# A change to a kernel

A Trainium2 kernel in Tile. Each change is traced through the code before it is run; then its result is given, and at the end why.

## The inputs

From the reference program:

~~~python
D_MODEL = 2048
BATCH = 1
SEQ = 256
DEPTH = 1
DEC_BATCH = 8
DEC_SEQ = 8
PAST_LEN = 2048
PAGE_SIZE = 128
MIX_WIDTH = D_MODEL
M_WIDTH = MIX_WIDTH // 2
M_HEADS = 4
M_DH = M_WIDTH // M_HEADS
G_WIDTH = MIX_WIDTH // 2
G_HEADS = 4
G_DK = G_WIDTH // 2 // G_HEADS
G_DV = G_WIDTH // G_HEADS
G_LOWRANK = 16
GLA_NORMALIZER = 16.0
D_FF = 11 * D_MODEL // 4
CONV_W = 3
CHUNK = 128
EPS = 1e-6
NEG_BIG = -1e30
kernel_name = "hybrid_mlstm_gla_convffn_step"
_drawn_inputs = setup_inputs
def setup_inputs(seed: int = 0) -> dict:
    key = jax.random.key(seed)
    ks = jax.random.split(key, 32)
    n_in = sum(_in_sizes())
    nrm = jax.random.normal
    f32 = jnp.float32
    return {
        "x_prompt": nrm(ks[0], (BATCH, SEQ, D_MODEL), f32),
        "x_sample": nrm(ks[1], (DEC_BATCH, DEC_SEQ, D_MODEL), f32),
        "state_mlstm_C": 0.05 * nrm(ks[2], (DEPTH, DEC_BATCH, M_HEADS, M_DH, M_DH), f32),
        "state_mlstm_n": 0.05 * nrm(ks[3], (DEPTH, DEC_BATCH, M_HEADS, M_DH), f32),
        "state_mlstm_m": nrm(ks[4], (DEPTH, DEC_BATCH, M_HEADS), f32),
        "state_gla_S": 0.05 * nrm(ks[5], (DEPTH, DEC_BATCH, G_HEADS, G_DK, G_DV), f32),
        "state_ffn_conv": nrm(ks[6], (DEPTH, DEC_BATCH, CONV_W - 1, D_FF), f32),
        "w_in": nrm(ks[7], (DEPTH, D_MODEL, n_in), f32) * D_MODEL ** -0.5,
        "mlstm_i_bias": 0.1 * nrm(ks[8], (DEPTH, M_HEADS), f32),
        "mlstm_f_bias": 3.0 + 0.5 * nrm(ks[9], (DEPTH, M_HEADS), f32),
        "gla_alpha_up": nrm(ks[10], (DEPTH, G_LOWRANK, G_HEADS * G_DK), f32) * G_LOWRANK ** -0.5,
        "gla_alpha_bias": 0.01 * nrm(ks[11], (DEPTH, G_HEADS * G_DK), f32),
        "mlstm_head_norm_w": 1.0 + 0.05 * nrm(ks[12], (DEPTH, M_WIDTH), f32),
        "gla_head_norm_w": 1.0 + 0.05 * nrm(ks[13], (DEPTH, G_WIDTH), f32),
        "w_branch_a": nrm(ks[14], (DEPTH, M_WIDTH, D_MODEL), f32) * M_WIDTH ** -0.5,
        "w_branch_b": nrm(ks[15], (DEPTH, G_WIDTH, D_MODEL), f32) * G_WIDTH ** -0.5,
        "w_out": nrm(ks[16], (DEPTH, D_MODEL, D_MODEL), f32) * D_MODEL ** -0.5,
        "norm_mix_w": 1.0 + 0.05 * nrm(ks[17], (DEPTH, D_MODEL), f32),
        "norm_ffn_w": 1.0 + 0.05 * nrm(ks[18], (DEPTH, D_MODEL), f32),
        "ffn_w_up": nrm(ks[19], (DEPTH, D_MODEL, D_FF), f32) * D_MODEL ** -0.5,
        "ffn_w_gate": nrm(ks[20], (DEPTH, D_MODEL, D_FF), f32) * D_MODEL ** -0.5,
        "ffn_conv_w": nrm(ks[21], (DEPTH, CONV_W, D_FF), f32) * CONV_W ** -0.5,
        "ffn_conv_b": 0.01 * nrm(ks[22], (DEPTH, D_FF), f32),
        "ffn_w_down": nrm(ks[23], (DEPTH, D_FF, D_MODEL), f32) * D_FF ** -0.5,
        "final_norm_w": 1.0 + 0.05 * nrm(ks[24], (D_MODEL,), f32),
    }
def setup_inputs(seed=0):
    import zlib
    import numpy as np
    out = dict(_drawn_inputs(seed))
    spreads = {}
    factors = {'gla_alpha_bias': 8.0,
     'mlstm_head_norm_w': 3.758,
     'gla_head_norm_w': 3.235,
     'ffn_conv_b': 8.0}
    for name, (base, spread) in spreads.items():
        noise = np.random.default_rng([zlib.crc32(name.encode()), seed]).standard_normal(out[name].shape)
        drawn = base * np.exp(spread * noise) if base else spread * noise
        out[name] = __import__('jax').numpy.asarray(drawn.astype(out[name].dtype))
    for name, factor in factors.items():
        out[name] = (out[name] * factor).astype(out[name].dtype)
    return out
~~~

## The kernel

This version passes the check below. Parts that the changes do not touch are left out, as marked.

~~~python
from contextlib import ExitStack
import concourse.bass as bass
import concourse.tile as tile
from concourse import mybir
from concourse.masks import make_identity
from concourse._compat import with_exitstack
F32 = mybir.dt.float32
F32R = mybir.dt.float32r
U8 = mybir.dt.uint8
AF = mybir.ActivationFunctionType
ALU = mybir.AluOpType
PSUM = bass.MemoryType.PSUM
P = 128
DM = 2048
NK = DM // P
T = 256
B = 8
S = 8
NS = B * S
N = T + NS
H = 4
DH = 256
DK = 128
DV = 256
DFF = 5632
NF = DFF // P
EPS = 1e-6
RAW = 4
NWARM = 8
BIG = 3.0e38
C_MQ, C_MK, C_MV, C_MO = 0, 1024, 2048, 3072
C_MI, C_MF = 4096, 4100
C_GQ, C_GK, C_GV, C_GR = 4104, 4616, 5128, 6152
C_AL, C_GA, C_GB = 7176, 7192, 9240
TOK = ((0, 128), (128, 128), (256, 64))
@with_exitstack
def step_kernel(ctx: ExitStack, tc: tile.TileContext, a: dict):
    nc = tc.nc
    cp = ctx.enter_context(tc.tile_pool(name="cp", bufs=1))
    tmps = ctx.enter_context(tc.tile_pool(name="tmps", bufs=8))
    ring = ctx.enter_context(tc.tile_pool(name="ring", bufs=3))
    ps = ctx.enter_context(tc.tile_pool(name="ps", bufs=4, space=PSUM))
    def big():
        return ps.tile([P, 512], F32, tag="big", name="big")
    def mx(name="mx"):
        return ps.tile([P, 512], F32, tag="mx", name=name)
    def tmp(name):
        return tmps.tile([P, N], F32, tag="tmp", name=name)
    w_in = a["w_in"][0]
    def weights(src, kc, mc, halves=1, tiles=None):
        raw = ring.tile([P, kc, mc * P], F32, tag="raw", name="raw", bufs=RAW)
        nc.sync.dma_start(raw, src.rearrange("(k p) c -> p k c", p=P))
        hi, lo = tiles or [ring.tile([P, kc, mc * P], F32R, tag=t, name=t, bufs=3) for t in ("wh", "wl")]
        for i in range(halves):
            ks = slice(i * kc // halves, (i + 1) * kc // halves)
            nc.scalar.activation(hi[:, ks], raw[:, ks], AF.Copy)
            nc.vector.tensor_tensor(lo[:, ks], raw[:, ks], hi[:, ks].bitcast(F32), op=ALU.subtract)
        return hi, lo
    def mm3(out, wh, wl, xh, xl, first, last):
        head = nc.tensor.matmul(out, wh, xh, start=first, stop=False)
        nc.tensor.matmul(out, wh, xl, start=False, stop=False)
        nc.tensor.matmul(out, wl, xh, start=False, stop=last)
        return head
    def part_product(out, w, c0, k0, nk, xh, xl, parts=None):
        kc = min(4, nk - k0)
        hi, lo = parts or weights(w[k0 * P:(k0 + kc) * P, c0:c0 + 256], kc, 2)
        for m in range(2):
            for kk in range(kc):
                k = k0 + kk
                head = mm3(out[m][:, :N], hi[:, kk, m * P:(m + 1) * P], lo[:, kk, m * P:(m + 1) * P],
                           xh[k], xl[k], k == 0, k == nk - 1)
        return head
    def product(w, c0, rows, xh, xl, heads=None):
        out = [big(), big()]
        for k0 in range(0, rows // P, 4):
            head = part_product(out, w, c0, k0, rows // P, xh, xl)
            if heads is not None:
                heads.append(head)
        return out
    ident = cp.tile([P, P], F32, name="ident")
    make_identity(nc, ident)
    ones = cp.tile([P, P], F32, name="ones")
    nc.vector.memset(ones, 1.0)
    onesr = cp.tile([P, P], F32R, name="onesr")
    nc.vector.memset(onesr.bitcast(F32), 1.0)
    epsc = cp.tile([P, 1], F32, name="epsc")
    nc.gpsimd.memset(epsc, EPS)
    onec = cp.tile([P, 1], F32, name="onec")
    nc.vector.memset(onec, 1.0)
    mhalf = cp.tile([P, 3], F32, name="mhalf")
    nc.gpsimd.memset(mhalf, -0.5)
    warm = cp.tile([P, 1], F32, name="warm")
    nc.scalar.activation(warm, onec, AF.Copy)
    def warmup(n):
        pw = mx("mx0")
        for _ in range(n):
            nc.tensor.matmul(pw[:, 0:P], ones, ones, start=True, stop=True)
    vecT = cp.tile([P, 52], F32, name="vecT")
    cwT = cp.tile([P, 2, 88], F32, name="cwT")
    rstd_bc = cp.tile([P, N], F32, name="rstd_bc")
    ibias = cp.tile([P, 1], F32, name="ibias")
    dram = ctx.enter_context(tc.tile_pool(name="dram", bufs=1, space=bass.MemoryType.DRAM))
    xT_d = [dram.tile([P, 4, N], F32, name=f"xTd{c}") for c in range(4)]
    def pool(name, bufs, side=None):
        p = tc.tile_pool(name=name, bufs=bufs, side=side, reuse_waits="tile")
        return p, p.__enter__()
    h_pool, hp = pool("hp", 1, "right")
    hH = [hp.tile([P, N], F32R, name=f"hH{k}") for k in range(NK)]
    hL = [hp.tile([P, N], F32R, name=f"hL{k}") for k in range(NK)]
    mg_pool, mg = pool("mg", 1)
    def evac_scaled(dst, pt, scale):
        nc.vector.scalar_tensor_tensor(dst, pt[:, :N], scale, rstd_bc, op0=ALU.mult, op1=ALU.mult)
    with tc.tile_pool(name="st", bufs=1) as st:
        vrow = st.tile([P, 3, P], F32, name="vrow")
        nmr = st.tile([16, P], F32, name="nmr")
        nc.scalar.dma_start(nmr, a["norm_mix_w"].rearrange("o (k p) -> (o k) p", p=P))
        nmw = st.tile([P, 16], F32, name="nmw")
        xn = st.tile([P, 3, DM], F32, name="xn")
        xT = [st.tile([P, 4, N], F32, name=f"xT{c}") for c in range(4)]
        gq_ps = [big(), big()]
        gk_ps = [big(), big()]
        gb5 = mg.tile([P, 5, N], F32, name="gb5")
        alup = mg.tile([P, 512], F32R, name="alup")
        alur = gb5.rearrange("p h n -> p (h n)")[:, 0:512]
        nc.gpsimd.memset(alur, 0.0)
        def x_load(c0, c1):
            nc.sync.dma_start(xn[0:64, 2, c0:c1], a["x_sample"].rearrange("b t c -> (b t) c")[:, c0:c1])
            nc.sync.dma_start(xn[:, 0:2, c0:c1], a["x_prompt"][0].rearrange("(b p) c -> p b c", p=P)[:, :, c0:c1])
        def w_tiles():
            return [ring.tile([P, 4, 256], F32, tag="raw", name="raw", bufs=RAW)] +                    [ring.tile([P, 4, 256], F32R, tag=t, name=t, bufs=3) for t in ("wh", "wl")]
        def w_fetch(w, c0, c, k0=0, k1=4):
            return nc.sync.dma_start(w[0][:, k0:k1], w_in[(4 * c + k0) * P:(4 * c + k1) * P, c0:c0 + 256]
                              .rearrange("(k p) c -> p k c", p=P))
        def w_split(w, ks):
            raw, hi, lo = (t[:, ks] for t in w)
            nc.scalar.activation(hi, raw, AF.Copy)
            nc.vector.tensor_tensor(lo, raw, hi.bitcast(F32), op=ALU.subtract)
        def x_turns(ks):
            pts = [mx("mx2") for _ in ks]
            for js in ((0, 1), (2,)):
                for k, pt in zip(ks, pts):
                    for j in js:
                        nc.tensor.transpose(pt[:, j * P:(j + 1) * P], xn[:, j, k * P:(k + 1) * P], ident)
            return pts
        def x_hi(k, pt):
            nc.scalar.activation(hH[k], pt[:, :N], AF.Copy, scale=nmw[:, k:k + 1])
        def x_lo(k, pt):
            nc.vector.scalar_tensor_tensor(hL[k], pt[:, :N], nmw[:, k:k + 1], hH[k].bitcast(F32),
                                           op0=ALU.mult, op1=ALU.subtract)
        def x_keep(k, pt):
            nc.vector.tensor_copy(xT[k // 4][:, k % 4], pt[:, :N])
        def rows(out, w, k):
            for m in range(2):
                mm3(out[m][:, :N], w[1][:, k % 4, m * P:(m + 1) * P], w[2][:, k % 4, m * P:(m + 1) * P],
                    hH[k], hL[k], k == 0, k == NK - 1)
        with tc.manual_schedule(engines={nc.tensor.engine, nc.scalar.engine, nc.vector.engine, nc.sync.engine}):
# ... lines 157 to 187 left out
            sums = st.tile([P, 3, 3], F32, name="sums")
            nc.vector.memset(sums, DM / 3.0)
            junk = st.tile([P, DM // 2], F32, name="junk")
            def x_squares(c):
                c0, c1 = ((0, 512), (512, 1536), (1536, 2048))[c]
                for j, (t0, tn) in enumerate(TOK):
                    nc.scalar.activation(junk[:tn, 0:c1 - c0], xn[:tn, j, c0:c1], AF.Square,
                                         accum_out=sums[:tn, j, c:c + 1])
            for c in range(4):
# ... lines 197 to 206 left out
                for k in range(4):
# ... lines 208 to 212 left out
                    if c < 3 and n < 2:
# ... lines 214 to 219 left out
                        elif n == 0:
                            w_split(nq, slice(0, 4))
                            if c == 2:
                                x_squares(2)
                                rs = mg.tile([P, 5], F32, name="rs")
                                nc.vector.tensor_reduce(rs[:, 0:3], sums, axis=mybir.AxisListType.X, op=ALU.add)
                                nc.vector.tensor_scalar(rs[:, 0:3], rs[:, 0:3], 1.0 / DM, EPS, op0=ALU.mult, op1=ALU.add)
                                with tc.high_priority():
                                    nc.gpsimd.tensor_tensor(rs[:, 0:3], rs[:, 0:3], mhalf, op=ALU.pow)
                    if c == 0:
# ... lines 230 to 235 left out
                if c < 3:
# ... lines 237 to 239 left out
                    else:
                        lh = [st.tile([P, P], F32, name=f"lh{j}") for j in range(3)]
# ... lines 242 to 248 left out
            gq, gk = (mg.tile([P, 2, N], F32, tag=t, name=t) for t in ("gq", "gk"))
# ... lines 250 to 254 left out
            nc.vector.tensor_tensor(alup[96:128], alur[96:128], alup[96:128].bitcast(F32), op=ALU.subtract)
        with tc.issue_after(spread.ins):
            for c in range(4):
                nc.gpsimd.dma_start(xT_d[c], xT[c])
        with tc.issue_after(last_fetch.ins):
            nc.sync.dma_start(ibias[0:4], a["mlstm_i_bias"].rearrange("o h -> h o"))
            nc.sync.dma_start(ibias[32:36], a["mlstm_f_bias"].rearrange("o h -> h o"))
# ... lines 262 to 278 left out
    def cw(j, c):
        return cwT[:, j // 2, (j % 2) * 44 + c:(j % 2) * 44 + c + 1]
    rows_d = dram.tile([4, 456], F32, name="rows")
    v_d = [dram.tile([P, 4, 256], F32, name=f"vd{i}") for i in range(8)]
    rs_d = dram.tile([64, 1], F32, name="rsd")
    hn_d = [dram.tile([P, 4, 160], F32, name=f"hn{i}") for i in range(8)]
    with tc.tile_pool(name="mc", bufs=1, reuse_waits="tile") as mc, \
            tc.tile_pool(name="wk", bufs=2, reuse_waits="tile") as wk:
        def w320(name):
            return wk.tile([P, N], F32, tag="w320", name=name, bufs=8)
        def srows(t):
            return t.rearrange("p (q y) -> p q y", q=4)[:, :, 0:16].rearrange("p q (g t) -> p g q t", t=S)
        segmask = mg.tile([P, N], F32, name="segmask")
        nc.gpsimd.memset(segmask, 1.0)
        nc.gpsimd.memset(segmask[:, 0:1], 0.0)
        nc.gpsimd.memset(segmask[:, T:].rearrange("p (b t) -> p b t", t=S)[:, :, 0:1], 0.0)
        segneg = w320("segneg")[0:4]
        nc.gpsimd.tensor_scalar(segneg, segmask[0:4], 1.0, BIG, op0=ALU.subtract, op1=ALU.mult)
        pmask = mc.tile([P, 448], F32, name="pmask")
        nc.gpsimd.memset(pmask, 0.0)
# ... lines 299 to 309 left out
        i16 = mc.tile([P, 16], F32, name="i16")
        nc.gpsimd.memset(i16, 1.0)
        nc.gpsimd.affine_select(i16, i16, pattern=[[-S, 16]], compare_op=ALU.is_ge, fill=0.0, base=0,
                                channel_multiplier=1)
        nc.gpsimd.affine_select(i16, i16, pattern=[[S, 16]], compare_op=ALU.is_ge, fill=0.0, base=S - 1,
                                channel_multiplier=-1)
        nc.gpsimd.tensor_tensor(i16[:, 0:8], i16[:, 0:8], i16[:, 8:16], op=ALU.add)
        bm = mc.tile([P, 4], F32, name="bm")
        nc.gpsimd.tensor_tensor(bm, i16[:, 0:4], i16[:, 4:8], op=ALU.add)
        qz = mc.tile([P, 2, 272], F32, name="qz")
        nc.gpsimd.memset(qz, 0.0)
        qzv = qz.rearrange("p d (g x) -> p d g x", x=136)[:, :, :, 0:128].rearrange("p d g (q y) -> p d g q y", y=32)
        lvl = {}
        lvl_f = w320("lvl_f")[:, 0:64]
        for h in (64, 32, 16, 8, 4, 2, 1):
            nb = 64 // h
            lv3 = lvl_f.rearrange("p (b t) -> p b t", t=h)
            nc.gpsimd.memset(lvl_f, 1.0)
            nc.gpsimd.affine_select(lv3, lv3, pattern=[[-2 * h, nb], [0, h]], compare_op=ALU.is_ge, fill=0.0,
                                    base=0, channel_multiplier=1)
            nc.gpsimd.affine_select(lv3, lv3, pattern=[[2 * h, nb], [0, h]], compare_op=ALU.is_ge, fill=0.0,
                                    base=h - 1, channel_multiplier=-1)
            m8 = mg.tile([P, 2, 64], U8, name=f"lvl{h}")
            nc.gpsimd.tensor_copy(m8[:, 0], lvl_f)
            nc.gpsimd.tensor_copy(m8[:, 1], lvl_f)
            lvl[h] = m8
        dg8 = mg.tile([P, 2, P], U8, name="dg8")
        nc.gpsimd.tensor_copy(dg8[:, 0], ident)
        nc.gpsimd.tensor_copy(dg8[:, 1], ident)
        galS = mc.tile([P, N], F32R, name="galS")
        mp9 = mc.tile([4, 9], F32, name="mp9")
        nc.gpsimd.memset(mp9[:, 0:1], 0.0)
        nc.gpsimd.dma_start(mp9[:, 1:9], a["state_mlstm_m"][0].rearrange("b h -> h b"))
        nc.gpsimd.dma_start(rs_d, rs[0:64, 2:3])
        for r in range(4):
            nc.gpsimd.dma_start(rs[32 * r:32 * r + 32, 3:5], rs_d.rearrange("(g x) o -> x (g o)", g=2))
        n0r = w320("n0r")[0:32, 0:DH]
        nc.gpsimd.dma_start(n0r, a["state_mlstm_n"][0].rearrange("b h d -> (b h) d"))
        graw = ring.tile([P, NK, 24], F32, tag="raw", name="graw", bufs=RAW)
        wv = w_in.rearrange("(k p) c -> p k c", p=P)
        nc.gpsimd.dma_start(graw[:, :, 0:8], wv[:, :, C_MI:C_MI + 8])
        nc.gpsimd.dma_start(graw[:, :, 8:24], wv[:, :, C_AL:C_AL + 16])
        pg = big()
        for k0 in range(0, NK, 8):
            raw = graw[:, k0:k0 + 8]
            wg = ring.tile([P, 8, P], F32R, tag="wh", name="wh", bufs=3)
            nc.gpsimd.memset(wg.bitcast(F32), 0.0)
            for r, d, e, n in ((0, 0, 64, 4), (4, 32, 96, 4), (8, 16, 48, 16)):
                nc.scalar.activation(wg[:, :, d:d + n], raw[:, :, r:r + n], AF.Copy)
                nc.vector.tensor_tensor(wg[:, :, e:e + n], raw[:, :, r:r + n], wg[:, :, d:d + n].bitcast(F32),
                                        op=ALU.subtract)
            for kk in range(8):
                k = k0 + kk
                nc.tensor.matmul(pg[:, :N], wg[:, kk], hH[k], start=(k == 0), stop=False)
                nc.tensor.matmul(pg[:, :N], wg[:, kk], hL[k], start=False, stop=(k == NK - 1))
        galT = mg.tile([P, N], F32, name="galT")
        nc.vector.tensor_tensor(galT, pg[:, :N], rstd_bc, op=ALU.mult)
        nc.scalar.activation(galS[0:64], galT[0:64], AF.Copy)
        nc.scalar.activation(galS[96:128], galT[0:32], AF.Copy)
        nc.vector.tensor_tensor(galS[64:96], galT[0:32], galS[0:32].bitcast(F32), op=ALU.subtract)
        fr = w320("fr")[32:36]
        nc.vector.scalar_tensor_tensor(fr, galT[32:36], ibias[32:36], galT[96:100], op0=ALU.add, op1=ALU.add)
        ir = w320("ir")[0:4]
        nc.vector.tensor_tensor(ir, galT[0:4], galT[64:68], op=ALU.add)
        nc.gpsimd.memset(gb5[:, 4], 0.0)
        er = gb5[32:36, 4]
        nc.vector.scalar_tensor_tensor(er, fr, -1.0, fr, op0=ALU.mult, op1=ALU.min)
        gb, gx = [], []
        for h in range(H):
            pz = mx("mx10")
            nc.tensor.matmul(pz[:, :N], alup[:, h * P:(h + 1) * P], galS, start=True, stop=True)
            xb = w320("xb")
            nc.vector.tensor_scalar(xb, pz[:, :N], abias[:, h:h + 1], None, op0=ALU.add)
            gb.append(gb5[:, h])
            nc.vector.scalar_tensor_tensor(gb[h], xb, -1.0, xb, op0=ALU.mult, op1=ALU.min)
            gx.append(xb)
        gw = mc.tile([96, N], F32, name="gw")
        me = mc.tile([4, 9], F32, name="me")
        cols = mc.tile([P, 3, 96], F32, name="cols")
        n0T = mc.tile([P, 2, 32], F32, name="n0T")
        def decays():
            nc.scalar.activation(gb5, gb5, AF.Exp)
            nc.scalar.activation(gb5, gb5, AF.Ln, bias=onec)
            for h in range(H):
                nc.vector.scalar_tensor_tensor(gx[h], gx[h], 0.0, gb[h], op0=ALU.min, op1=ALU.subtract)
                nc.vector.tensor_tensor_scan(gb[h], segmask, gx[h], initial=0.0, op0=ALU.mult, op1=ALU.add)
            nc.vector.scalar_tensor_tensor(fr, fr, 0.0, er, op0=ALU.min, op1=ALU.subtract)
            br = w320("br")
            nc.vector.tensor_tensor_scan(br[32:36], segmask[32:36], fr, initial=0.0, op0=ALU.mult, op1=ALU.add)
            nc.vector.tensor_copy(br[0:4], br[32:36])
            b4 = br[0:4]
            nc.gpsimd.memset(gw, 0.0)
            nc.vector.scalar_tensor_tensor(gw[0:4], ir, ibias[0:4], b4, op0=ALU.add, op1=ALU.subtract)
            gm = w320("gm")[0:4]
            nc.vector.tensor_copy(gm, gw[0:4])
            gms = gm[:, T:].rearrange("p (b t) -> p b t", t=S)
            nc.vector.tensor_tensor(gm[:, 0:1], gm[:, 0:1], mp9[:, 0:1], op=ALU.max)
            nc.vector.tensor_tensor(gms[:, :, 0:1], gms[:, :, 0:1], mp9[:, 1:9].unsqueeze(2), op=ALU.max)
            R1 = wk.tile([P, 512], F32, tag="AT", name="R1")[0:4, 0:456]
            M4 = R1[:, 0:N]
            nc.vector.tensor_tensor_scan(M4, segneg, gm, initial=0.0, op0=ALU.add, op1=ALU.max)
            mr = w320("mr")[0:4]
            nc.vector.tensor_tensor(mr, b4, M4, op=ALU.add)
            nc.scalar.activation(gw[64:68], mr, AF.Exp, scale=-1.0)
            rp = w320("rp")[0:4, 0:P]
            nc.gpsimd.memset(rp, 1.0)
            nc.scalar.activation(srows(rp), mr[:, T:].rearrange("p (g q t) -> p g q t", g=2, q=4), AF.Exp, scale=-1.0)
            M4s = M4[:, T:].rearrange("p (b t) -> p b t", t=S)
            mrs = mr[:, T:].rearrange("p (b t) -> p b t", t=S)
            wi = R1[:, N:N + 64].rearrange("p (b t) -> p b t", t=S)
            nc.vector.tensor_tensor(wi, mp9[:, 1:9].unsqueeze(2).broadcast_to([4, B, S]), M4s, op=ALU.subtract)
            nc.scalar.activation(R1[:, N:N + 64], R1[:, N:N + 64], AF.Exp)
            nc.vector.tensor_copy(me[:, 0:1], mr[:, T - 1:T])
            nc.vector.tensor_copy(me[:, 1:9].unsqueeze(2), mrs[:, :, S - 1:S])
            dr = R1[:, N + 64:N + 72]
            nc.vector.tensor_tensor(dr.unsqueeze(2), mp9[:, 1:9].unsqueeze(2), M4s[:, :, S - 1:S], op=ALU.subtract)
            nc.scalar.activation(dr, dr, AF.Exp)
            we = w320("we")[0:4]
            nc.vector.tensor_tensor(we[:, 0:T], gw[0:4, 0:T], M4[:, T - 1:T].broadcast_to([4, T]), op=ALU.subtract)
            nc.vector.tensor_tensor(we[:, T:].rearrange("p (b t) -> p b t", t=S),
                                    gw[0:4, T:].rearrange("p (b t) -> p b t", t=S),
                                    M4s[:, :, S - 1:S].broadcast_to([4, B, S]), op=ALU.subtract)
            nc.scalar.activation(gw[32:36, 0:T], we[:, 0:T], AF.Exp)
            nc.scalar.activation(R1[:, N + 72:N + 136], we[:, T:], AF.Exp)
            pc = mx("mx6")
            for j, (t0, tn) in enumerate(TOK):
                nc.tensor.transpose(pc[:tn, j * 96:(j + 1) * 96], gw[:, t0:t0 + tn], ident[0:96, 0:96])
            nc.tensor.transpose(pc[:, 384:388], rp, ident[0:4, 0:4])
            nc.vector.tensor_copy(cols[:, 0:2], pc[:, 0:192].rearrange("p (j c) -> p j c", j=2))
            nc.vector.tensor_copy(cols[0:64, 2], pc[0:64, 192:288])
            nc.vector.tensor_copy(cols[:, 2, 64:68], pc[:, 384:388])
            nc.gpsimd.dma_start(rows_d, R1)
            pn = mx("mx5")
            for d in range(2):
                nc.tensor.transpose(pn[:, d * 32:(d + 1) * 32], n0r[:, d * P:(d + 1) * P], ident[0:32, 0:32])
            nc.vector.tensor_copy(n0T.rearrange("p d c -> p (d c)"), pn[:, :64])
        nT = mc.tile([P, 2, 36], F32, name="nT")
        asp = mc.tile([P, 2, P], F32R, name="asp")
        nc.gpsimd.memset(asp.bitcast(F32), 0.0)
        vH, vL, vs = (mc.tile([P, 2, 264], F32R, name=t)[:, :, 0:258] for t in ("vH", "vL", "vs"))
        for t, one in ((vH, 1.0), (vL, 0.0), (vs[0:64], 1.0), (vs[64:128], 0.0)):
            nc.gpsimd.memset(t[:, :, 256:258].bitcast(F32), one)
        def proj2(tag, c0, scale, heads=None):
            t = mg.tile([P, 2, N], F32, tag=tag, name=tag, bufs=1)
            for m, pt in enumerate(product(w_in, c0, DM, hH, hL, heads)):
                evac_scaled(t[:, m], pt, scale)
            return t
        def proj1(dst, c0, scale):
            pt = big()
            for k0 in (0, 8):
                hi, lo = weights(w_in[k0 * P:(k0 + 8) * P, c0:c0 + P], 8, 1)
                for kk in range(8):
                    k = k0 + kk
                    mm3(pt[:, :N], hi[:, kk], lo[:, kk], hH[k], hL[k], k == 0, k == NK - 1)
            evac_scaled(dst, pt, scale)
        def quads(name):
            t = w320(name)[:, 0:256]
            return t, t.rearrange("p (g r x) -> p g r x", g=2, r=4)
        def tok4(t):
            return t.rearrange("p (g x) -> p g x", g=2).unsqueeze(2).broadcast_to([P, 2, 4, 32])
        def turn(pairs):
            (dst, src), *rest = pairs
            first = nc.tensor.transpose(dst, src, ident)
            with tc.issue_after(first.ins):
                for dst, src in rest:
                    nc.tensor.transpose(dst, src, ident)
        def natural_pairs(pa, src):
            return [(pa[:, j * 256 + m * P:j * 256 + (m + 1) * P], src[:, m, j * P:(j + 1) * P])
                    for m in (1, 0) for j in range(2)]
        def natural(src):
            pa = mx("mx7")
            turn(natural_pairs(pa, src))
            return pa
        def turned(i, c0, heads=None):
            vt = wk.tile([P, 640], F32, tag="v", name="vt", bufs=1)
            vp = vt[:, 0:512].rearrange("p (b j m f) -> p m j b f", b=4, j=2, m=2)
            vq = vt[:, 512:640].rearrange("p (g m f) -> p m g f", g=2, m=2)
            for m, pt in enumerate(product(w_in, c0, DM, hH, hL, heads)):
                nc.vector.transpose(vp[:, m], pt[:, 0:T].rearrange("p (j b f) -> p j b f", j=2, b=4))
                nc.vector.transpose(vq[:, m], pt[:, T:N].rearrange("p (g f) -> p g f", g=2))
            nc.gpsimd.dma_start(v_d[i][:, :, 0:128], vt[:, 0:512].rearrange("p (b c) -> p b c", b=4))
            nc.gpsimd.dma_start(v_d[i][:, :, 128:256], vt[:, 512:640].unsqueeze(1).broadcast_to([P, 4, 128]))
        def fetched(i, behind):
            vn = tmps.tile([P, 4, 256], F32, tag="hn", name="vn", bufs=1)
            with tc.issue_after(behind.ins):
                for b in range(4):
                    nc.scalar.dma_start(vn[32 * b:32 * b + 32], v_d[i][:, b].rearrange("(i t) c -> t i c", t=32))
            return vn
# ... lines 498 to 514 left out
        def sample_values(pi, A, w):
            for g in range(2):
                Ag = A[32 * g:32 * g + 32, 32 * g:32 * g + 32].rearrange("p (q t) -> p q t", t=S)
                def quad(r):
                    return asp[32 * r:32 * r + 32, g].rearrange("p (q y) -> p q y", q=4)[:, :, 8 * g:8 * g + 8]
                for r in (g, g + 2):
                    nc.scalar.activation(quad(r), Ag, AF.Copy)
                for r in (1 - g, 3 - g):
                    nc.vector.tensor_tensor(quad(r), Ag, quad(g).bitcast(F32), op=ALU.subtract)
            for g in range(2):
                nc.tensor.matmul(pi[:, 0:w], asp[:, g], vs[:, g, 0:w], start=False, stop=(g == 1))
        def numerators(name, A, vn, w):
            vH, vL = vn
            AH = wk.tile([P, 384], F32R, tag="AH", name="AH", bufs=1)
            AL = wk.tile([P, 384], F32R, tag="AL", name="AL", bufs=1)
            nc.scalar.activation(AH, A[:, 0:384], AF.Copy)
            nc.vector.tensor_tensor(AL, A[:, 0:384], AH.bitcast(F32), op=ALU.subtract)
            for blocks in (((0, 0),), ((0, P), (1, T))):
                po = mx(name)
                terms = [(x[:, c:c + P], v[:, j, 0:w]) for j, c in blocks for x, v in ((AH, vH), (AH, vL), (AL, vH))]
                for i, (x, v) in enumerate(terms):
                    nc.tensor.matmul(po[:, 0:w], x, v, start=(i == 0), stop=(i == len(terms) - 1))
                yield po
        def normed(po, head, floor=None):
            sc = wk.tile([P, 3, 4], F32, tag="sc", name="sc")
# ... lines 540 to 545 left out
            for j in range(3):
                sq = w320("sq")[:, 0:256]
                nc.scalar.activation(sq, po[j][:, 0:256], AF.Square, accum_out=sc[:, j, 0:1],
                                     **(dict(scale=sc[:, j, 1:2]) if floor else {}))
            nc.vector.tensor_scalar(ss, ss, 1.0 / 256, EPS, op0=ALU.mult, op1=ALU.add)
            nc.gpsimd.tensor_tensor(ss, ss, mhalf, op=ALU.pow)
            if floor:
                nc.vector.tensor_tensor(ss, ss, rr, op=ALU.mult)
            hs = wk.tile([P, 768], F32, tag="hs", name="hs", bufs=1)
# ... lines 555 to 566 left out
        def outer(out, kn, vn, w):
            for j in range(2):
                for i, (k_, v_) in enumerate(((kn[0], vn[0]), (kn[0], vn[1]), (kn[1], vn[0]))):
                    nc.tensor.matmul(out, k_[:, j], v_[:, j, 0:w], start=(i == 0 and j == 0), stop=(i == 2 and j == 1))
        def stacked(src, w):
            ks = wk.tile([P, 512], F32R, tag="ks", name="ks", bufs=1)
            nc.scalar.activation(ks[:, 0:w], src, AF.Copy)
            for r in (32, 96):
                nc.vector.tensor_tensor(ks[r:r + 32, 0:w], src[r:r + 32], ks[r:r + 32, 0:w].bitcast(F32), op=ALU.subtract)
            return ks[:, 0:w].bitcast(F32)
        def inter(qs, state, w):
            nd = qs.shape[1]
            for d in range(nd):
                nc.vector.tensor_copy(qzv[:, d, :, :, 0:S], qs[:, d].rearrange("p (g q t) -> p g q t", g=2, q=4))
            pi = mx("mxi")
            for g in range(2):
                for d in range(nd):
                    for r in range(4):
                        c0 = (4 * g + r) * 32
                        nc.tensor.matmul(pi[32 * r:32 * r + 32, 0:w], qz[:, d, c0:c0 + 32], state(4 * g + r, d),
                                         start=(g == 0 and d == 0), stop=False)
            return pi
        def gla_head(h, q, k, v):
            st0 = wk.tile([P, B, DV + 4], F32, tag="state", name="S0", bufs=3)[:, :, 0:DV]
            nc.sync.dma_start(st0, a["state_gla_S"][0, :, h].rearrange("b d e -> d b e"))
            vn = values(v)
            b = gb[h]
            AT = wk.tile([P, 512], F32, tag="AT", name="AT")
            nc.gpsimd.memset(AT, 0.0)
            ATp = AT.rearrange("p (j c) -> p j c", j=2)[:, :, 0:P]
            ATs = AT[0:64, 384:448]
            pr = wk.tile([P, 2, N], F32R, tag="kH", name="pr", bufs=1).rearrange("p d n -> p (d n)")[:, 0:480].bitcast(F32)
            b2, q2, k2 = (t.rearrange("p (i x) -> p i x", x=2) for t in (b, q, k))
            d1, p1 = w320("d1")[:, 0:160], pr[:, 320:480]
            nc.vector.tensor_tensor(d1, b2[:, :, 1], b2[:, :, 0], op=ALU.subtract)
            nc.scalar.activation(d1, d1, AF.Exp, scale=1.0 / 16)
# ... lines 603 to 605 left out
            prH, prL = (wk.tile([P, 2, N], F32R, tag=t, name="pr" + t, bufs=1).rearrange("p d n -> p (d n)")[:, 0:480]
# ... lines 607 to 618 left out
            for levels in ((128, 64, 32, 16), (8, 4, 2)):
                zs = []
                for hh in levels:
                    w = N if hh <= 4 else T
                    nb = w // (2 * hh)
                    d = w320("lv_d")
                    z = w320("lv_z")
                    def view(t):
                        return t[:, :w].rearrange("p (b x t) -> p b x t", x=2, t=hh)
# ... lines 628 to 645 left out
                first = nc.tensor.matmul(out, zl, zr, start=True, stop=True)
                with tc.issue_after(first.ins):
                    for out, zl, zr in rest:
                        nc.tensor.matmul(out, zl, zr, start=True, stop=True)
# ... lines 650 to 664 left out
            qe = wk.tile([P, 1, 64], F32, tag="qe", name="qe", bufs=1)
# ... lines 666 to 669 left out
            normed(list(numerators("mx13", AT, vn, 256)) + [pi], 4 + h)
            kd = w320("kd")
            nc.vector.tensor_tensor(kd[:, 0:T], b[:, T - 1:T].broadcast_to([P, T]), b[:, 0:T], op=ALU.subtract)
            nc.vector.tensor_tensor(kd[:, T:].rearrange("p (b t) -> p b t", t=S),
# ... lines 674 to 678 left out
            ebe = wk.tile([P, B], F32, tag="ebe", name="ebe")
# ... lines 680 to 682 left out
            kH, kL = (wk.tile([P, 2, 256], F32R, tag=t, name=t, bufs=1)[:, :, 0:P] for t in ("knH", "knL"))
# ... lines 684 to 689 left out
            sp = wk.tile([P, 512], F32, tag="AT", name="sp")
            nc.scalar.copy(sp[:, 0:256], pS[:, 0:256])
            nc.gpsimd.dma_start(a["o_S_p"][0, 0, h], sp[:, 0:256])
            for b0 in range(0, B, 4):
                km = wk.tile([P, 512], F32R, tag="km", name="km")
# ... lines 695 to 697 left out
                for i in range(0, 4, 2):
# ... lines 699 to 702 left out
                    for ii in range(2):
                        bb = b0 + i + ii
                        nc.vector.scalar_tensor_tensor(st0[:, bb], st0[:, bb], ebe[:, bb:bb + 1],
                                                       pS[:, ii * 256:(ii + 1) * 256], op0=ALU.mult, op1=ALU.add)
            nc.gpsimd.dma_start(a["o_S_s"][0, :, h].rearrange("b d e -> d b e"), st0)
            return lv_last
        def mlstm_head(h, q, k, v, behind):
            c0t = []
            for half in range(2):
                t = wk.tile([P, 4, 2, DH + 4], F32, tag="state", name="C0", bufs=3)
                for bb in range(4):
                    nc.sync.dma_start(t[:, bb, :, 0:DH], a["state_mlstm_C"][0, half * 4 + bb, h].rearrange("(c p) e -> p c e", p=P))
                c0t.append(t)
            vn = values(v)
            pa = natural(k)
            kH, kL = (wk.tile([P, 2, 256], F32R, tag=t, name=t, bufs=1) for t in ("knH", "knL"))
# ... lines 719 to 722 left out
            qp, kp = ([wk.tile([P, 2, N], F32R, tag=t + i, name=t + i, bufs=1) for i in "HL"] for t in ("q", "k"))
# ... lines 724 to 727 left out
            for i in behind:
                order.enter_context(tc.issue_after(i.ins))
            bc = wk.tile([P, 456], F32, tag="bc", name="bc", bufs=2)
            nc.gpsimd.dma_start(bc, rows_d[h:h + 1].broadcast_to([P, 456]))
            D = wk.tile([P, 512], F32, tag="AT", name="D")
            nc.vector.scalar_tensor_tensor(D[:, 0:T], bc[:, 0:T], cols[:, 0, h:h + 1], pmask[:, 0:T],
                                           op0=ALU.subtract, op1=ALU.max)
            nc.vector.scalar_tensor_tensor(D[:, T:384], bc[:, P:T], cols[:, 1, h:h + 1], pmask[:, T:384],
                                           op0=ALU.subtract, op1=ALU.max)
            nc.vector.scalar_tensor_tensor(D[0:64, 384:448], bc[0:64, T:N], cols[0:64, 2, h:h + 1],
                                           pmask[0:64, 384:448], op0=ALU.subtract, op1=ALU.max)
            nc.scalar.activation(D[:, 0:384], D[:, 0:384], AF.Exp, scale=-1.0)
            nc.scalar.activation(D[0:64, 384:448], D[0:64, 384:448], AF.Exp, scale=-1.0)
            qi = wk.tile([P, 2, 64], F32, tag="qi", name="qi", bufs=1)
            nc.vector.tensor_tensor(qi, q[:, :, T:], bc[:, N:N + 64].unsqueeze(1).broadcast_to([P, 2, 64]), op=ALU.mult)
            dec = wk.tile([P, B], F32, tag="dec", name="dec")
            nc.vector.tensor_copy(dec, bc[:, N + 64:N + 72])
            n0h = n0T.rearrange("p d (b h) -> p d b h", h=H)[:, :, :, h]
            for half in range(2):
                for c in (DH, DH + 1):
                    nc.gpsimd.tensor_copy(c0t[half][:, :, :, c], n0h[:, :, 4 * half:4 * half + 4].rearrange("p d b -> p b d"))
            n1 = nT[:, :, 4:36].rearrange("p d (b h) -> p d b h", h=H)[:, :, :, h]
# ... lines 750 to 752 left out
            for d in range(2):
                kr, kr4 = quads("kr")
                nc.vector.tensor_tensor(kr4, tok4(k[:, d, T:]), tok4(bc[:, N + 72:N + 136]), op=ALU.mult)
                for g in range(2):
                    pairs.append((pk[:, g * 256 + d * P:g * 256 + (d + 1) * P], kr[:, g * P:(g + 1) * P]))
                ksum = wk.tile([P, B], F32, tag="ksum", name="ksum")
                nc.vector.tensor_reduce(ksum.rearrange("p (g b) -> p g b", g=2),
                                        kr4[:, :, 0].rearrange("p g (b t) -> p g b t", t=S),
                                        axis=mybir.AxisListType.X, op=ALU.add)
                nc.vector.tensor_tensor(n1[:, d], n1[:, d], ksum, op=ALU.add)
            turn(pairs[::-1])
            ks = stacked(pk, 512)
            pi = inter(qi, lambda b, d: c0t[b // 4][:, b % 4, d, 0:DH + 2], DH + 2)
            order.close()
            pS = mx("mx18")
# ... lines 768 to 774 left out
            nc.vector.tensor_tensor(D[0:64, 384:448], D[0:64, 384:448], pS[0:64, 384:448], op=ALU.mult)
            sample_values(pi, D[0:64, 384:448], DH + 2)
            normed(list(numerators("mx21", D, vn, DH + 2)) + [pi], h,
                   lambda j: cols[:, j, 64 + h:65 + h])
            co = wk.tile([P, 512], F32, tag="AT", name="co")
# ... lines 780 to 783 left out
                nc.scalar.copy(nT[:, d, h:h + 1], pC[:, 256:257])
            nc.gpsimd.dma_start(a["o_C_p"][0, 0, h].rearrange("(c p) e -> p c e", p=P),
                                co.rearrange("p (c e) -> p c e", c=2))
            for b0 in range(0, B, 2):
                km = wk.tile([P, 512], F32R, tag="km", name="km")
                kmv = km.rearrange("p (b d) -> p b d", b=2)
                nc.vector.tensor_tensor(kmv,
                                        ks[:, 256 * (b0 // 4):256 * (b0 // 4) + 256].unsqueeze(1).broadcast_to([P, 2, DH]),
                                        bm[:, b0 % 4:b0 % 4 + 2].unsqueeze(2).broadcast_to([P, 2, DH]), op=ALU.mult)
                for i in range(2):
                    bb = b0 + i
                    pC = mx("mx24")
                    for d in range(2):
                        nc.tensor.matmul(pC[:, d * 256:(d + 1) * 256], kmv[:, i, d * P:(d + 1) * P],
                                         vs[:, b0 // 4, 0:256], start=True, stop=True)
                    cf = c0t[bb // 4][:, bb % 4, :, 0:DH]
                    nc.vector.scalar_tensor_tensor(cf, cf, dec[:, bb:bb + 1], pC.rearrange("p (c e) -> p c e", c=2),
                                                   op0=ALU.mult, op1=ALU.add)
                    nc.gpsimd.dma_start(a["o_C_s"][0, bb, h].rearrange("(c p) e -> p c e", p=P), cf)
        for h in range(H):
            if h == 2:
                gq, gk = (mg.tile([P, 2, N], F32, tag=t, name=t) for t in ("gq", "gk"))
            if h >= 2:
                proj1(gq[:, h % 2], C_GQ + 128 * h, DK ** -0.5)
                proj1(gk[:, h % 2], C_GK + 128 * h, 1.0)
            heads = []
            turned(2 * h, C_GV + 256 * h)
            turned(2 * h + 1, C_MV + 256 * h, heads)
            if h == 0:
                decays()
            gv = fetched(2 * h, heads[2])
            levels = gla_head(h, gq[:, h % 2], gk[:, h % 2], gv)
            heads = []
            mq = proj2("q", C_MQ + 256 * h, 1.0, heads)
            mk = proj2("k", C_MK + 256 * h, DH ** -0.5, heads)
            mv = fetched(2 * h + 1, heads[4])
            mlstm_head(h, mq, mk, mv, levels if h == 0 else ())
        pN = mx("mx23")
        for d in range(2):
            nc.tensor.transpose(pN[0:36, d * P:(d + 1) * P], nT[:, d], ident)
        nout = w320("nout")[0:36, 0:DH]
        nc.vector.tensor_copy(nout, pN[0:36, 0:256])
        nc.gpsimd.dma_start(a["o_n_p"][0, 0], nout[0:4])
        nc.gpsimd.dma_start(a["o_n_s"][0].rearrange("b h d -> (b h) d"), nout[4:36])
        nc.gpsimd.dma_start(a["o_m_p"][0].rearrange("o h -> h o"), me[:, 0:1])
        nc.gpsimd.dma_start(a["o_m_s"][0].rearrange("b h -> h b"), me[:, 1:9])
    yp_pool, yp = pool("yp", 1)
    yH, yL = [None] * 16, [None] * 16
    for i, tag in enumerate(("gq", "gk", "q", "k"), 8):
        y2 = mg.tile([P, 2, N], F32R, tag=tag, name=f"y{i}", bufs=1)
        yH[i], yL[i] = y2[:, 0], y2[:, 1]
    for i in (12, 13, 14, 15, 0, 1, 2, 3, 4, 5, 6, 7):
        yH[i] = yp.tile([P, N], F32R, name=f"yH{i}")
        yL[i] = yp.tile([P, N], F32R, name=f"yL{i}")
    def split(dH, dL, src):
        nc.scalar.activation(dH, src, AF.Copy)
        nc.vector.tensor_tensor(dL, src, dH.bitcast(F32), op=ALU.subtract)
    for br, c0 in ((1, C_GR), (0, C_MO)):
        for j in range(4):
            hn = tmps.tile([P, 4, 256], F32, tag="hn", name="hn", bufs=1)[:, :, 0:160]
            for r in range(4):
                nc.sync.dma_start(hn[32 * r:32 * r + 32], hn_d[4 * br + j][:, r].rearrange("(i f) c -> f i c", f=32))
            for m, pt in enumerate(product(w_in, c0 + 256 * j, DM, hH, hL)):
                i = br * 8 + 2 * j + m
                g = tmp("g")
                nc.vector.tensor_tensor(g, pt[:, :N], rstd_bc, op=ALU.mult)
                s = tmp("s")
                nc.scalar.activation(s, g, AF.Sigmoid)
                if br:
                    nc.gpsimd.tensor_tensor(s, s, g, op=ALU.mult)
                for t0, tn, c in ((0, P, 32 * m), (P, P, 64 + 32 * m), (T, 32, 128 + 16 * m), (T + 32, 32, 136 + 16 * m)):
# ... lines 855 to 859 left out
    mH = [mp.tile([P, N], F32R, name=f"mH{i}") for i in range(16)]
    mL = [mp.tile([P, N], F32R, name=f"mL{i}") for i in range(16)]
    wa, wb, wo = a["w_branch_a"][0], a["w_branch_b"][0], a["w_out"][0]
    for j in range(8):
        acc = []
        for br, (wg, wbr) in enumerate(((C_GA, wa), (C_GB, wb))):
# ... lines 866 to 871 left out
            for m, pt in enumerate(product(wbr, 256 * j, DM // 2, yH[br * 8:], yL[br * 8:])):
# ... lines 873 to 875 left out
                else:
                    nc.gpsimd.tensor_tensor(sg[m], sg[m], acc[m], op=ALU.add)
                    split(mH[2 * j + m], mL[2 * j + m], sg[m])
    yp_pool.__exit__(None, None, None)
    mg_pool.__exit__(None, None, None)
    x_pool, xp = pool("xp", 1)
    x2p = [xp.tile([P, 384], F32, name=f"x2_{k}") for k in range(NK)]
# ... lines 883 to 886 left out
    rstd2 = xp.tile([P, N], F32, name="rstd2")
    sacc = xp.tile([P, N], F32, name="sacc")
    pq = mx("mx25")
    for j in range(8):
        for m, pt in enumerate(product(wo, 256 * j, DM, mH, mL)):
            k = 2 * j + m
            nc.vector.tensor_tensor(x2[k], pt[:, :N], x2[k], op=ALU.add)
            nc.vector.tensor_scalar(hH[k], x2[k], nfw[:, k:k + 1], None, op0=ALU.mult)
            nc.vector.scalar_tensor_tensor(hL[k], x2[k], nfw[:, k:k + 1], hH[k].bitcast(F32),
# ... lines 896 to 898 left out
            if 0 < k < 14:
                nc.gpsimd.tensor_tensor(sacc, sacc, sq, op=ALU.add)
            elif k >= 14:
                nc.tensor.matmul(pq[:, :N], ones, sq, start=(k == 14), stop=False)
# ... lines 903 to 907 left out
    conv0 = fp.tile([P, 704], F32, name="conv0")
    conv1 = fp.tile([P, 18, NF], F32, name="conv1")
    c0src = a["state_ffn_conv"][0].rearrange("b j (c p) -> (b j c) p", p=P)
    with tc.tile_pool(name="c0", bufs=2, side="right", reuse_waits="tile") as c0p:
        for i in range(6):
            r0, rn = i * P, min(P, 704 - i * P)
            cr = c0p.tile([P, P], F32, tag="cr", name="cr")
            nc.gpsimd.dma_start(cr[:rn], c0src[r0:r0 + rn])
# ... lines 916 to 922 left out
    yn = yo.tile([P, 3, DM], F32, name="yn")
    wu, wg, wd = a["ffn_w_up"][0], a["ffn_w_gate"][0], a["ffn_w_down"][0]
    LU = T + 2 + B * (S + 2)
    for p0, pn in ((0, 8), (8, 8), (16, 8), (24, 8), (32, 12)):
        last = p0 + pn == NF
        aH, aL = [], []
        for c0 in range(p0, p0 + pn, 2):
            gel = []
            for m, pt in enumerate(product(wu, c0 * P, DM, hH, hL)):
                c = c0 + m
                u = tp.tile([P, LU], F32, tag="u", name="u")
# ... lines 934 to 941 left out
                uc = tp.tile([P, LU], F32, tag="uc", name="uc")
                uv = uc[:, 0:LU - 2]
                nc.scalar.activation(uv, u[:, 0:LU - 2], AF.Identity, scale=cw(0, c), bias=cw(3, c))
                nc.vector.scalar_tensor_tensor(uv, u[:, 1:LU - 1], cw(1, c), uv, op0=ALU.mult, op1=ALU.add)
                nc.vector.scalar_tensor_tensor(uv, u[:, 2:LU], cw(2, c), uv, op0=ALU.mult, op1=ALU.add)
                nc.scalar.activation(uv, uv, AF.Gelu_apprx_tanh)
                gel.append(uc)
            for m, pt in enumerate(product(wg, c0 * P, DM, hH, hL)):
# ... lines 950 to 955 left out
                xh = ap.tile([P, N], F32R, tag="aH", name="aH")
                xl = ap.tile([P, N], F32R, tag="aL", name="aL")
# ... lines 958 to 960 left out
        if last:
            cv = conv1.rearrange("p r c -> p (r c)")
            for i in range(7):
                r0, rn = i * P, min(P, 18 * NF - i * P)
                pt = mx("mx29")
                nc.tensor.transpose(pt[:rn, 0:P], cv[:, r0:r0 + rn], ident)
                ct = tp.tile([P, P], F32, tag="ct", name="ct")
# ... lines 968 to 973 left out
        if last:
            h_pool.__exit__(None, None, None)
            ts_pool, ts = pool("ts", 1, "right")
            fbc = ts.tile([P, DM], F32, name="fbc")
            nc.gpsimd.dma_start(fbc, a["final_norm_w"].rearrange("(o c) -> o c", o=1).broadcast_to([P, DM]))
            ss = ts.tile([P, 3, 4], F32, name="ss")
            rs = ts.tile([P, 3], F32, name="rs")
            tsw = []
        nw = pn - 2 if last else pn
        for j in range(8):
            for m, pt in enumerate(product(wd[p0 * P:(p0 + nw) * P], 256 * j, nw * P, aH, aL)):
                k = 2 * j + m
                nc.vector.tensor_tensor(x2[k], pt[:, :N], x2[k], op=ALU.add)
            if last and j % 2:
                cb = j // 2
                tsw.append(weights(wd[(NF - 2) * P:NF * P, cb * 512:(cb + 1) * 512], 2, 4,
                                   tiles=[ts.tile([P, 2, 512], F32R, name=f"tw{x}{cb}") for x in "hl"]))
    aS = [ts.tile([P, P], F32R, name=f"aS{i}") for i in range(2)]
# ... lines 992 to 996 left out
    def rows_of(cb, t0):
        b = (mx("mx28") if t0 != 0 else big())
        for kk in range(4):
            nc.tensor.matmul(b[:, kk * P:(kk + 1) * P], x2p[4 * cb + kk][:, t0:t0 + P], ident,
                             is_transpose=True, start=(kk == 0), stop=False)
        return b
    def squares(src, j, cb, tn):
        junk = ts.tile([P, 512], F32, tag="junk", name="junk", bufs=2)
        nc.scalar.activation(junk[:tn], src, AF.Square, accum_out=ss[:tn, j, cb:cb + 1])
    def scale(j, tn):
        r = rs[:tn, j:j + 1]
        nc.vector.tensor_reduce(r, ss[:tn, j, 0:3], axis=mybir.AxisListType.X, op=ALU.add)
        nc.vector.tensor_scalar(r, r, 1.0 / DM, EPS, op0=ALU.mult, op1=ALU.add)
        nc.vector.scalar_tensor_tensor(r, ss[:tn, j, 3:4], 1.0 / DM, r, op0=ALU.mult, op1=ALU.add)
        nc.gpsimd.tensor_tensor(r, r, mhalf[:tn, 0:1], op=ALU.pow)
        return r
    def cols_of(cb):
        return slice(cb * 512, (cb + 1) * 512)
    for cb in range(4):
# ... lines 1016 to 1021 left out
        s1 = ts.tile([64, 512], F32, tag="s1", name="s1", bufs=2)
        nc.scalar.copy(s1, b[64:128])
        xs = yn[0:64, 2, cols_of(cb)]
        nc.vector.tensor_tensor(xs, b[0:64], s1, op=ALU.add)
        squares(xs, 2, cb, 64)
    r = scale(2, 64)
# ... lines 1028 to 1063 left out
TCKW = dict(schedule_with_timeline_sim=True)
_INS = ["x_prompt", "x_sample", "state_mlstm_C", "state_mlstm_n", "state_mlstm_m", "state_gla_S",
# ... lines 1066 to 1069 left out
_OUTS = [("o_y_p", (1, T, DM)), ("o_y_s", (B, S, DM)),
         ("o_C_p", (1, 1, H, DH, DH)), ("o_n_p", (1, 1, H, DH)), ("o_m_p", (1, 1, H)),
         ("o_S_p", (1, 1, H, DK, DV)), ("o_cv_p", (1, 1, 2, DFF)),
         ("o_C_s", (1, B, H, DH, DH)), ("o_n_s", (1, B, H, DH)), ("o_m_s", (1, B, H)),
         ("o_S_s", (1, B, H, DK, DV)), ("o_cv_s", (1, B, 2, DFF))]
def kernel(**inputs):
# ... lines 1076 to 1080 left out
    for name in _INS:
        arrays["in_" + name] = np.ascontiguousarray(inputs[name])
        a[name] = nc.dram_tensor("in_" + name, arrays["in_" + name].shape, F32, kind="ExternalInput").ap()
    for name, shape in _OUTS:
        a[name] = nc.dram_tensor(name, shape, F32, kind="ExternalOutput").ap()
    with tile.TileContext(nc, **TCKW) as tc:
        step_kernel(tc, a)
    r = run_bass_kernel_spmd(nc, [arrays], core_ids=[0])
    return tuple(r.results[0][name] for name, _ in _OUTS)
~~~

## The check

Each version is built for the chip and then run in the instruction-level simulator with its race detector on. The run must end, and the outputs must be finite and agree with the reference within bounds. A version can fail by a data race, a semaphore race, a deadlock, NaN or inf, wrong values, a read of memory that it has not written, or a refusal by the build. The simulator fills memory that was never written with NaN and refuses most reads of bytes that still belong to an earlier tile. Tile gives a tile its slot at its first write; tiles of one tag take their slots in the order in which the code first writes them, while other ready work may be reordered; a deadlock over slots is found when the kernel is built.

## Change 1, to the kernel above

~~~diff
--- before.py
+++ after.py
@@ -390,9 +390,11 @@
         def decays():
             nc.scalar.activation(gb5, gb5, AF.Exp)
             nc.scalar.activation(gb5, gb5, AF.Ln, bias=onec)
-            for h in range(H):
-                nc.vector.scalar_tensor_tensor(gx[h], gx[h], 0.0, gb[h], op0=ALU.min, op1=ALU.subtract)
-                nc.vector.tensor_tensor_scan(gb[h], segmask, gx[h], initial=0.0, op0=ALU.mult, op1=ALU.add)
+            scanned(0)
+        def scanned(h):
+            nc.vector.scalar_tensor_tensor(gx[h], gx[h], 0.0, gb[h], op0=ALU.min, op1=ALU.subtract)
+            nc.vector.tensor_tensor_scan(gb[h], segmask, gx[h], initial=0.0, op0=ALU.mult, op1=ALU.add)
+        def head_gates():
             nc.vector.scalar_tensor_tensor(fr, fr, 0.0, er, op0=ALU.min, op1=ALU.subtract)
             br = w320("br")
             nc.vector.tensor_tensor_scan(br[32:36], segmask[32:36], fr, initial=0.0, op0=ALU.mult, op1=ALU.add)
@@ -816,6 +818,12 @@
             heads = []
             mq = proj2("q", C_MQ + 256 * h, 1.0, heads)
             mk = proj2("k", C_MK + 256 * h, DH ** -0.5, heads)
+            if h == 0:
+                with tc.issue_after(heads[0].ins):
+                    head_gates()
+                for i in range(1, H):
+                    with tc.issue_after(heads[i].ins):
+                        scanned(i)
             mv = fetched(2 * h + 1, heads[4])
             mlstm_head(h, mq, mk, mv, levels if h == 0 else ())
         pN = mx("mx23")
~~~

### Trace

1. The hunks in order.
 - `decays()` keeps Exp and Ln over `gb5`, then calls `scanned(0)` instead of looping over four heads.
 - New `scanned(h)` has the two VectorE instructions on `gx[h]`, `gb[h]` and `segmask`.
 - The rest of the old body becomes `head_gates()`. It touches `fr`, `er`, `ir`, `segneg`, `n0r`, `mp9`, `gw`, `me`, `cols`, `n0T` and `rows_d`, plus new tiles of tag `w320` (`br`, `gm`, `mr`, `rp`, `we`), `R1` of tag `AT`, and `pc` and `pn` of tag `mx`.
 - In the loop at `h == 0`, after `proj2("k", ...)`, `head_gates()` runs under `issue_after(heads[0].ins)` and `scanned(1..3)` under `heads[1..3]`. `gla_head(0)` is now traced before all of these.

2. Names and bounds. `heads = []` is reset before `proj2("q")`. A product over 2048 rows makes 2048/128/4 = 4 parts, so q and k together give 8 entries, and `heads[0]` to `heads[3]` exist. `head_gates` closes over `fr`, `er`, `ir` and `gw`, all bound earlier in the block. `R1` stays inside the function. No name is missing.

3. Does a consumer now read before the writer in trace order? `gla_head(0)` reads `gb[0]`, which `scanned(0)` has written. `gb[1]` to `gb[3]` are first read at h = 1 and later, after `scanned(1..3)`. `cols`, `rows_d` and `n0T` are read in `mlstm_head(0)` (`bc` loads `rows_d[h:h + 1]`, `c0t` takes `n0h`), traced after `head_gates()`. `me` is read only at the end. The printed lines of `gla_head` call `normed(..., 4 + h)` with no floor, so they need no `cols`. Every printed read follows its write, and Tile makes the dependencies. Data order holds.

4. What does `issue_after` do here? It adds edges only from instructions on the engine of the given one, TensorE. In `head_gates()` that covers the transposes into `pc` and `pn`. In `scanned(i)` both instructions are on VectorE, so no edge appears, and `scanned(1..3)` may run as soon as Ln is done. The transposes go behind `heads[0]`, a matmul of `proj2("q")`, which needs only `hH`, `hL`, weights and `big` banks. No cycle arises from these edges by themselves.

5. Operands. The instructions are unchanged; only their place moved. Partition ranges 0:4, 32:36, 64:68 and engines are as before. Legality is not altered.

6. Tag `w320`, `bufs=8`, is the place where order matters. First writes before the loop: `segneg`, `lvl_f`, `n0r`, `fr`, `ir`, then four `xb`. That is 9 tiles. `lvl_f` dies with the masks, so 8 are live before the scans:
 segneg, n0r, fr, ir, xb0, xb1, xb2, xb3.
 Before the change, all four scans released the `xb` slots, then `br` and its followers were written, and `segneg`, `n0r`, `fr`, `ir` had their last reads in `decays()`. `gla_head(0)` then found the slots coming free without waiting for anything of its own.

7. After the change, which tiles are live while `gla_head(0)` takes slots? `xb0` goes after `scanned(0)`; `xb1..3` go too, since step 4 shows nothing holds `scanned(1..3)`. Four slots are free. The other four:
 - `fr` is last read by the scan that first writes `br`.
 - `ir` is last read by the write to `gw[0:4]`, which reads `b4`, part of `br`.
 - `segneg` is last read by the scan into `M4`, which needs `gm`, another `w320` tile.
 - `n0r` is last read by the transposes into `pn`, an `mx` tile traced after every `mx` tile of `gla_head(0)`.
 `br` is a `w320` tile whose first write comes in the code after every `w320` tile of `gla_head(0)`. Tiles of one tag get slots in that order, so `br` cannot pass ahead. These four slots are therefore held until `gla_head(0)` has placed its last `w320` tile; `n0r` too, unless its `mx` turn comes earlier.

8. How many slots does `gla_head(0)` need at once? `d1` comes and goes. Then `for levels in ((128, 64, 32, 16), (8, 4, 2))` with, per level, `d = w320("lv_d")` and `z = w320("lv_z")`, and a list `zs`. After the inner loop come the matmuls: `first = nc.tensor.matmul(out, zl, zr, ...)`, and the rest under `issue_after(first.ins)`. Trips of the first group, assuming the z tiles stay until those matmuls:
 - hh = 128: d, z1: 2 slots.
 - hh = 64: z1, d, z2: 3.
 - hh = 32: z1, z2, d, z3: 4.
 - hh = 16: z1, z2, z3, d, z4: 5.
 Four are available. `z4` cannot get a slot while `d` of its own level is still to be read for it.

9. Could a z tile be freed earlier? A matmul on `z1` is ready early if it is `first`. Lines 628 to 645, which order the pairs, are left out. The printed helpers of the same form put the latest operand first: `natural_pairs` runs `m in (1, 0)` and `mlstm_head` calls `turn(pairs[::-1])`. If `first` uses `z4`, then z1 to z3 wait behind it, and `z4` waits for a slot that only `br` and its followers can free, which wait behind `z4` in the tag. That is a closed ring. If `first` uses `z1`, its slot returns in time and four slots suffice. How `z` is computed from `d` is also unseen.

10. Remaining tags. `AT` (2 buffers) now goes `AT`, `sp`, `R1`, `D`. `sp` ends with the store to `o_S_p`, and `R1` ends with its last reader and the store to `rows_d`; each can finish once its own inputs arrive. `mx` (4 banks): `pc` and `pn` follow `gla_head(0)`'s tiles, which drain without them. The second level group (8, 4, 2) needs z1, z2, d, z3 = 4 slots, which just fits. `sq`, `kd` and similar are short-lived. None of these closes a ring.

11. Weighing. Data order, bounds and legality hold, so races and stale reads are unlikely. The moved `br`, `gm` and their companions leave `segneg`, `n0r`, `fr` and `ir` holding half of `w320` across `gla_head(0)`, whose four-level group appears to need five slots. The forecast is a slot deadlock found at build. The unseen pair order is the remaining doubt; if it frees `z1` early, the version should pass.

Verdict before the run: it deadlocks (chance of passing: 36 in 100).

### Result

The version deadlocked.

~~~text
DeadlockException: Deadlock detected!
Tile S0_2115 (needed by I-2116, InstDMACopy from kernel.py::593) is waiting for a slot of tag 'state' of pool 'wk' (bufs=3); all of that tag's slots are held by C0_1615, C0_1620, S0_1089.
Tile qe_3328 (needed by I-3329, InstActivation from kernel.py::668) is waiting for a slot of tag 'qe' (without tag= or offset=, a tile's tag is its name) of pool 'wk' (bufs=1); all of that tag's slots are held by qe_2224.
Tile ebe_3392 (needed by I-3393, InstActivation from kernel.py::682) is waiting for a slot of tag 'ebe' (without tag= or offset=, a tile's tag is its name) of pool 'wk' (bufs=2); all of that tag's slots are held by ebe_1262, ebe_2288.
Tile lv_z_1145 (needed by I-1149, InstTensorTensor from kernel.py::635) is waiting for a slot of tag 'w320' of pool 'wk' (bufs=8); all of that tag's slots are held by fr_782, ir_784, lv_d_1144, lv_z_1124, lv_z_1131, lv_z_1138, n0r_723, segneg_640.
Tile pr_2131 (needed by I-2135, InstTensorTensor from kernel.py::605) is waiting for a slot of tag 'kH' of pool 'wk' (bufs=1); all of that tag's slots are held by kH_1650.
Tile vn_2110 (needed by I-2111, InstDMACopy from kernel.py::498) is waiting for a slot of tag 'hn' of pool 'tmps' (bufs=1); all of that tag's slots are held by vn_1610.
Tile q_2338 (needed by I-2461, InstTensorScalarPtr from kernel.py::112) is waiting for a slot of tag 'q' (without tag= or offset=, a tile's tag is its name) of pool 'mg' (bufs=1); all of that tag's slots are held by q_1312.
Tile k_2463 (needed by I-2586, InstTensorScalarPtr from kernel.py::112) is waiting for a slot of tag 'k' (without tag= or offset=, a tile's tag is its name) of pool 'mg' (bufs=1); all of that tag's slots are held by k_1437.
Tile big_2832 (needed by I-2839, InstMatmult from kernel.py::60) is waiting for a slot of tag 'big' (without tag= or offset=, a tile's tag is its name) of pool 'ps' (bufs=4); all of that tag's slots are held by big_2339, big_2340, big_2464, big_2465.
[cut]
~~~

## Trying a fix

Steps 7 to 9 found this fault: lv_z_1145 is the fifth level slot, while segneg_640, n0r_723, fr_782 and ir_784 hold four and lv_d_1144 with three lv_z the rest. fr and ir can live in their own rows of galT.

~~~diff
--- before.py
+++ after.py
@@ -368,7 +368,7 @@
         nc.scalar.activation(galS[96:128], galT[0:32], AF.Copy)
         nc.vector.tensor_tensor(galS[64:96], galT[0:32], galS[0:32].bitcast(F32), op=ALU.subtract)
-        fr = w320("fr")[32:36]
+        fr = galT[32:36]
         nc.vector.scalar_tensor_tensor(fr, galT[32:36], ibias[32:36], galT[96:100], op0=ALU.add, op1=ALU.add)
-        ir = w320("ir")[0:4]
+        ir = galT[0:4]
         nc.vector.tensor_tensor(ir, galT[0:4], galT[64:68], op=ALU.add)
         nc.gpsimd.memset(gb5[:, 4], 0.0)
~~~

Only segneg and n0r now hold w320 slots across gla_head(0), leaving six where the four-level group needs five. galT has its own slot in mg, so no space is added. All three galS instructions read galT before the in-place sums in program order, and rows 64:68 and 96:100 stay untouched. The remaining doubt is a left-out line that reads galT or needs more slots at once, or a second deadlock hidden by this one. Chance of passing: 84 in 100.

The patched version passed the check.

The run confirms that freeing the slots of `fr` and `ir` clears the deadlock and that the in-place sums keep the outputs within bounds; it was not run on a chip. The patch cures the fault. The sums into `galT` now wait for the `galS` instructions that read those rows. Loading `n0r` inside `head_gates()`, just before `pn`, would be another place to free a slot.

## Why change 1 failed

The deciding rule, stated with the check, is that tiles of one tag take slots in the order in which the code first writes them. In the kernel that passes, `decays()` held the last readers of all four tiles and was traced before `gla_head(0)`, so none of them had to wait behind the `w320` tiles of `gla_head(0)` to give up its slot.

On a chip. The build stops while the instructions are being ordered, so no program exists and nothing reaches a chip.

The trace in hindsight. The forecast was right, by the right cause. Steps 7 and 8 decided it, and both hold. Step 9 rested on left-out lines for the pair order; the result shows that no z slot returned in time, so the pair on `z1` did not come first. It also bears out the assumption in step 8 as far as it matters. Step 10 named no second fault, and none appeared in the patched version.

To carry over. When a block holding the last readers of tiles is moved after code that takes slots of the same tag, add the tiles that cannot be released before that code is through to the peak of that code, and compare the sum with `bufs`. Where the last readers need tiles of that tag that the moved block itself writes, those tiles cannot overtake the code now ahead, so the readers cannot run early to free the slots.
